# A change to a kernel

A Trainium2 kernel in raw Bass. Each change is traced through the code before it is run; then its result is given, and at the end why.

## The inputs

From the reference program:

~~~python
D_MODEL = 1024
BATCH = 1
SEQ = 256
DEPTH = 2
HEAD_DIM = 64
HGRN_WIDTH = D_MODEL // 4
HGRN_HEADS = HGRN_WIDTH // HEAD_DIM
HGRN_KEY_DIM = HEAD_DIM
HGRN_VAL_DIM = HEAD_DIM
HGRN_KEY_WIDTH = HGRN_HEADS * HGRN_KEY_DIM
HGRN_CHUNK = 64
ATTN_WIDTH = 3 * D_MODEL // 8
ATTN_HEADS = ATTN_WIDTH // HEAD_DIM
DILATED_PAIRS = ((128, 1), (512, 4), (2048, 16))
ATTN_BLOCK = 128
NUM_BUCKETS = 32
MAX_DISTANCE = 2048
SSM_WIDTH = D_MODEL - HGRN_WIDTH - ATTN_WIDTH
SSM_HEADS = SSM_WIDTH // HEAD_DIM
SSM_GROUPS = 2
SSM_STATE = 128
SSM_CONV = 4
SSM_CHUNK = 64
SSM_CONV_CH = SSM_WIDTH + 2 * SSM_GROUPS * SSM_STATE
MIX_WIDTH = HGRN_WIDTH + ATTN_WIDTH + SSM_WIDTH
IN_SIZES = (HGRN_KEY_WIDTH, HGRN_KEY_WIDTH, HGRN_WIDTH, HGRN_WIDTH, ATTN_WIDTH, ATTN_WIDTH, ATTN_WIDTH, SSM_WIDTH, SSM_CONV_CH, SSM_HEADS)
IN_COLS = 2 * HGRN_KEY_WIDTH + 2 * HGRN_WIDTH + 3 * ATTN_WIDTH + SSM_WIDTH + SSM_CONV_CH + SSM_HEADS
PEER_HEADS = 8
PEER_NKEYS = 128
PEER_DKEY = 128
def setup_inputs(seed=0):
    out = dict(first_inputs(seed))
    for name, value in second_inputs(seed + 1).items():
        if name != "x":
            out[name + "_2"] = value
    return out
def setup_inputs(seed=0):
    import zlib
    import numpy as np
    out = dict(_drawn_inputs(seed))
    spreads = {}
    factors = {'hgrn_norm_w': 6.446,
     'q_norm_w': 8.0,
     'k_norm_w': 8.0,
     'rel_bias': 3.554,
     'ssm_d': 5.503,
     'ssm_norm_w': 3.073,
     'ffn_norm_w': 8.0,
     'peer_w_query': 2.682,
     'peer_sub_keys': 2.692,
     'peer_down': 2.978,
     'peer_up': 2.681,
     'norm_mix_2': 4.598,
     'norm_ffn_2': 2.954,
     'norm_final_2': 8.21,
     'rg_conv_b_2': 3.059,
     'rg_b_a_2': 29.031,
     'rg_b_x_2': 22.028,
     'nsa_b_gate_2': 64.0,
     'nsa_pe_k_2': 64.0,
     'nsa_pe_v_2': 64.0}
    for name, (base, spread) in spreads.items():
        noise = np.random.default_rng([zlib.crc32(name.encode()), seed]).standard_normal(out[name].shape)
        drawn = base * np.exp(spread * noise) if base else spread * noise
        out[name] = jnp.asarray(drawn.astype(out[name].dtype))
    for name, factor in factors.items():
        out[name] = (out[name] * factor).astype(out[name].dtype)
    return out
~~~

## The kernel

This version passes the check below. Parts that the changes do not touch are left out, as marked.

~~~python
from contextlib import ExitStack
import numpy as np
import concourse.bass as bass
from concourse import mybir
F32 = mybir.dt.float32
U32 = mybir.dt.uint32
U8 = mybir.dt.uint8
ALU = mybir.AluOpType
ACT = mybir.ActivationFunctionType
AX = mybir.AxisListType
P = 128
T = 256
# ... lines 13 to 17 left out
SLOT = KD * 512
SLOTS = 3
# ... lines 20 to 27 left out
NKEYS = 128
# ... lines 29 to 32 left out
RING = 4
# ... lines 34 to 43 left out
HALF = NKEYS // 2
# ... lines 45 to 47 left out
TILES = TILES0 + TILES1 + TILES2
GBUF = 4
CUT = tuple(HALF + 3 + 31 * n // 20 for n in range(GROUPS))
LATE_TILES = range(HALF, NKEYS, 2)
# ... lines 52 to 60 left out
PAIRS = NKEYS
# ... lines 62 to 71 left out
def buffer_of(layer, i):
    return (i + 2 * layer) % RING
# ... lines 74 to 93 left out
def program(nc, I, out):
    ctx = ExitStack()
    with ctx:
        def sb(n, s, d=F32):
            return ctx.enter_context(nc.sbuf_tensor(n, s, d))
        ring = sb("weight_ring", [P, SLOTS * SLOT])
# ... lines 100 to 119 left out
        picked = sb("choice_by_pair", [P, 2, TILES])
# ... lines 121 to 181 left out
        at4 = Places(HALF * DT_TOK)
# ... lines 183 to 223 left out
        scratch = ring[:, 2 * SLOT:3 * SLOT]
# ... lines 225 to 243 left out
            "mix_turned mix_T key_scores scores_copied"
        ).split()
        stream_names = "step_loaded0 step_loaded1 step_loaded2 step_loaded3 step_used hidden_ready stream_added dve_chain".split()
        peer_names = (
            "gate_bent gate_exp_ready choice_ready choice_turned choice_T "
            "onehots_equal onehots_ready gates_product hidden_kept gated late_gated routing_done pack_ready "
            "pair_dot pair_act pair_weight pair_added pair_rows down_done down_copied back_turned"
        ).split()
        mlp_names = "hidden_act hidden_gated".split()
        late_names = (
            "rg_gates rg_gate_act rg_half rg_tanh rg_root_in rg_root rg_state "
            "cmp_hidden cmp_bias cmp_biased cmp_act cmp_out cmp_copied nsa_scores nsa_biased nsa_negmax nsa_probs "
            "nsa_turned nsa_PT nsa_product nsa_copied nsa_gates nsa_loaded final_out"
        ).split()
        names = front_names + stream_names + peer_names + mlp_names + late_names
        S = {n: ctx.enter_context(nc.semaphore(n)) for n in names}
        block_loaded = [ctx.enter_context(nc.semaphore(f"block_loaded{i}")) for i in range(SLOTS)]
        cols_loaded = ctx.enter_context(nc.semaphore("cols_loaded"))
        params_loaded = ctx.enter_context(nc.semaphore("params_loaded"))
        zeros_ready = ctx.enter_context(nc.semaphore("zeros_ready"))
        first_loaded = ctx.enter_context(nc.semaphore("first_loaded"))
        const_loaded = ctx.enter_context(nc.semaphore("const_loaded"))
        bias_product = ctx.enter_context(nc.semaphore("bias_product"))
        masks_ready = ctx.enter_context(nc.semaphore("masks_ready"))
        bounds_exp = ctx.enter_context(nc.semaphore("bounds_exp"))
        bounds_done = ctx.enter_context(nc.semaphore("bounds_done"))
        bias_ready = ctx.enter_context(nc.semaphore("bias_ready"))
        bias_stored = ctx.enter_context(nc.semaphore("bias_stored"))
        section_done = ctx.enter_context(nc.semaphore("section_done"))
        section_open = ctx.enter_context(nc.semaphore("section_open"))
        section_passed = ctx.enter_context(nc.semaphore("section_passed"))
        pack_moved = ctx.enter_context(nc.semaphore("pack_moved"))
        pair_loaded = [ctx.enter_context(nc.semaphore(f"pair_loaded{i}")) for i in range(GBUF)]
        out_stored = ctx.enter_context(nc.semaphore("out_stored"))
        toep_dram = nc.dram_tensor("distance_bias_scratch", (AH, 384), F32, kind="Internal").ap()
        block = ctx.enter_context(nc.Block())
        def section_end(eng, n):
            eng.drain().then_inc(section_done, 1)
            eng.wait_ge(section_open, n + 1)
            eng.sem_inc(section_passed, 1)
        @block.sync
        def _(sp):
            def block(n, b, load):
                s = slot_of(n, b)
                sp.dma_start(ring[:, s * SLOT:(s + 1) * SLOT], load(b)).then_inc(block_loaded[s], 16)
            def dense(n, load, loaded=SLOTS):
                for b in range(loaded, SECTION_BLOCKS[n]):
                    if b >= SLOTS:
                        sp.wait_ge(S["proj_done"], 2 * (b - SLOTS + 1) + 2 * (b == HYBRID_BLOCKS - 1))
                    block(n, b, load)
            def clear(group):
                for name in group:
                    sp.sem_clear(S[name])
            def mixer_loads():
                sp.dma_start(TOEP, bass.AP(tensor=toep_dram.tensor, offset=0, ap=[[1, P], [384, AH], [1, T]])).then_inc(
                    S["toeplitz_loaded"], 16)
                sp.dma_start(sel[0:SH, :, :], I["c_sel"]).then_inc(S["sel_loaded"], 16)
            def stream(n, steps, load, ahead=None):
                sp.wait_ge(S["proj_done"], 2 * SECTION_BLOCKS[n])
                for r in range(RING):
                    sp.dma_start(ring[:, r * 2048:(r + 1) * 2048], load(r)).then_inc(S[f"step_loaded{r}"], 16)
                if ahead:
                    sp.wait_ge(S["hidden_ready"], 1)
                    sp.wait_ge(S["hidden_act"], 1)
                    sp.wait_ge(S["hidden_gated"], 1)
                    clear(front_names)
                with sp.Fori(1, steps // RING) as it:
                    for r in range(RING):
                        sp.wait_ge(S["step_used"], it * RING + (r - RING + 1))
                        sp.dma_start(ring[:, r * 2048:(r + 1) * 2048], load(it * RING + r)).then_inc(
                            S[f"step_loaded{r}"], 16)
                if ahead:
                    for b in range(SLOTS):
                        sp.wait_ge(S["step_used"], steps - 2 if b == 0 else steps + 3)
                        block(n + 1, b, ahead)
            def peer(l, load, ahead):
                last_in_slot = {slot_of(l, b): b for b in range(HYBRID_BLOCKS)}
                for i in range(PAIRS):
                    r = buffer_of(l, i)
                    if i < RING:
# ... lines 324 to 332 stand in the diff
                        clear(front_names[:len(front_names) // 2])
                    if i == PAIRS // 2 + 20:
                        clear(front_names[len(front_names) // 2:])
                sp.wait_ge(S["late_gated"], NKEYS - 1 - CUT[0])
                sp.wait_ge(S["pair_added"], TILES - GBUF)
                for b in range(SLOTS):
                    if b:
                        sp.wait_ge(S["step_used"], PAIRS // 2 - 4 + 2 * b)
                    block(l + 1, b, ahead)
            def section_clear(n, group):
                sp.wait_ge(section_done, n * 4 + 4)
                sp.sem_inc(section_passed, 1)
                clear(group)
                sp.drain().then_inc(section_open, 1)
            hybrid_block = [lambda b: I["dense_h"][0, b], lambda b: I["dense_h"][1, b]]
            sp.dma_start(X[:], I["x"].rearrange("b (t p) d -> p (b t) d", p=P)).then_inc(first_loaded, 16)
            sp.dma_start(ident[:], I["c_ident"]).then_inc(first_loaded, 16)
            block(0, 0, hybrid_block[0])
            for dst, name in ((lball, "lower_bounds_in"), (arena[:, 30300:31324].rearrange("p (l t) -> p l t", t=P), "c_masks"),
                              (causal, "c_causal"), (anti, "c_anti"), (iota, "c_iota")):
                sp.dma_start(dst[:], I[name]).then_inc(const_loaded, 16)
            sp.dma_start(arena[0:NUM_BUCKETS + 1, 31600:31600 + AH], I["rel_bias_aug"]).then_inc(const_loaded, 16)
            sp.dma_start(arena[0:NUM_BUCKETS + 1, 31700:31700 + 384], I["c_bucket"]).then_inc(const_loaded, 16)
            block(0, 1, hybrid_block[0])
            block(0, 2, hybrid_block[0])
            sp.wait_ge(bias_ready, 1)
            sp.dma_start(toep_dram, arena[0:AH, 32200:32200 + 384]).then_inc(bias_stored, 16)
            sp.wait_ge(bias_stored, 16)
            rg_block = lambda b: I["dense_rg"][b]
            nsa_block = lambda b: I["dense_nsa"][b]
            mixer_loads()
            dense(0, hybrid_block[0])
            peer(0, lambda i: I["experts"][0, i], hybrid_block[1])
            section_clear(0, stream_names + peer_names)
            mixer_loads()
            dense(1, hybrid_block[1])
            peer(1, lambda i: I["experts"][1, i], rg_block)
            section_clear(1, stream_names)
            for dst, name in ((ncol, "cols_nsa"), (nrow, "rows_nsa"), (ZC[:, :, 2, 0:32], "pe_nsa"), (W2[0:64], "w2_nsa"), (dcon, "c_distance"),
                              (valid, "c_valid")):
                src = I[name].partition_broadcast(P) if name == "rows_nsa" else I[name]
                sp.dma_start(dst, src).then_inc(S["nsa_loaded"], 16)
            dense(2, rg_block)
            stream(2, STEPS_MLP, lambda i: I["mlp"][0, i], nsa_block)
            section_clear(2, stream_names + mlp_names)
            dense(3, nsa_block)
            stream(3, STEPS_MLP, lambda i: I["mlp"][1, i])
            y = out["y"].rearrange("b (t p) d -> p (b t) d", p=P)
            for tt in range(TT):
                sp.wait_ge(S["final_out"], tt + 1)
                sp.dma_start(y[:, tt, :], XN[:, tt, :]).then_inc(out_stored, 16)
            sp.wait_ge(out_stored, 16 * TT)
        @block.tensor
        def _(pe):
            mm = nc.tensor.matmul
            section = [0]
            def turn(o, i, n=P):
                return nc.tensor.transpose(o, i, ident[0:n, 0:n])
            def norm(count):
                for _ in range(16):
                    mm(bank[1][:, 0:P], ident[:], ident[:], start=True, stop=True)
                for tt in range(TT):
                    pe.wait_ge(S["norm_scaled"], count * TT + tt + 1)
                    for kq in range(2):
                        for k in range(4):
                            last = turn(bank[tt * 2 + kq][:, k * P:(k + 1) * P],
                                        XN[:, tt, (kq * 4 + k) * P:(kq * 4 + k + 1) * P])
                        last.then_inc(S["norm_turned"], 1)
            def turn_rows(src, turned):
                for tt in range(TT):
                    for kq in range(2):
                        for k in range(4):
                            last = turn(bank[tt * 2 + kq][:, k * P:(k + 1) * P],
                                        src[:, tt, (kq * 4 + k) * P:(kq * 4 + k + 1) * P])
                        last.then_inc(turned, 1)
            def blk(b):
                s = slot_of(section[0], b)
                pe.wait_ge(block_loaded[s], 16 * loads_until(section[0], b))
                if b >= 2:
                    pe.wait_ge(S["proj_out_act"], b - 1)
                    pe.wait_ge(S["proj_out_dve"], b - 1)
                return ring[:, s * SLOT:(s + 1) * SLOT].rearrange("p (k n) -> p k n", k=KD)
# ... lines 415 to 423 left out
            def out_rows(first):
                w = [blk(first), blk(first + 1)]
                for tt in range(TT):
                    for c in range(2):
                        for k in range(KD):
                            last = mm(bank[4 + 2 * ((first + c) % 2) + tt][:], HT[:, k, tt * P:(tt + 1) * P], w[c][:, k, :],
                                      start=k == 0, stop=k == KD - 1)
                        last.then_inc(S["proj_done"], 1)
            def out_halves(first, src, ready):
                w = [blk(first), blk(first + 1)]
                for k0 in (0, KD // 2):
                    pe.wait_ge(ready, k0 + KD // 2)
                    for tt in range(TT):
                        for c in range(2):
                            for k in range(k0, k0 + KD // 2):
                                last = mm(bank[4 + 2 * ((first + c) % 2) + tt][:], src[:, k, tt * P:(tt + 1) * P], w[c][:, k, :],
# ... lines 440 to 442 left out
            def columns(b, tiles=4, small=0, between={}):
                w = blk(b)
                for j in range(tiles + bool(small)):
                    m = P if j < tiles else small
# ... lines 447 to 453 left out
            def stream(steps):
                outs = [bank[4 + o] for o in range(4)]
                def up(i, r):
                    pe.wait_ge(S[f"step_loaded{r}"], i * (16 // RING) + 16 if isinstance(i, int) else i * 4 + 16)
                    for k in range(KD):
                        last = mm(bank[r % 2][:, 0:T], ring[:, r * 2048 + k * P:r * 2048 + (k + 1) * P], HT[:, k, :],
                                  start=k == 0, stop=k == KD - 1)
                    last.then_inc(S["hidden_ready"], 1)
                def down(i, r, first=False, final=False):
                    pe.wait_ge(S["hidden_gated"], i + (r + 1))
                    for o in range(4):
                        last = mm(outs[o][:], act_c[:, r, (o // 2) * P:(o // 2 + 1) * P],
                                  ring[:, r * 2048 + 1024 + (o % 2) * 512:r * 2048 + 1024 + (o % 2 + 1) * 512],
                                  start=first, stop=final)
                        if final or o == 3:
                            last.then_inc(S["step_used"], 1)
                up(0, 0)
                up(0, 1)
                for r in range(RING):
                    down(0, r, first=r == 0)
                    up(RING if r + 2 >= RING else 0, (r + 2) % RING)
                with pe.Fori(1, steps // RING - 1) as it:
                    for r in range(RING):
                        down(it * RING, r)
                        up(it * RING + (RING if r + 2 >= RING else 0), (r + 2) % RING)
                i = steps - RING
                for r in range(RING):
                    down(i, r, final=r == RING - 1)
                    if r + 2 < RING:
                        up(i, r + 2)
            pe.wait_ge(first_loaded, 32)
            def hybrid(l):
# ... lines 486 to 601 left out
                columns(2, tiles=3, small=SH, between={(1, 3): lambda: level(1), (2, 0): lambda: level(2), (2, 3): lambda: level(3),
# ... lines 603 to 689 left out
            def peer(l):
                def hidden(s):
                    i, r = s // 2, buffer_of(l, s // 2)
                    pe.wait_ge(S[f"step_loaded{r}"], 16 * (i // RING + 1))
                    pe.wait_ge(S["hidden_kept"], kept(s - 3) if s >= 3 else 2)
                    w = ring[:, r * 2048 + (s % 2) * 1024:r * 2048 + (s % 2 + 1) * 1024]
# ... lines 696 to 707 left out
                def back(s):
                    i = NKEYS // 2 + s // 2
                    r = buffer_of(l, i)
                    pe.wait_ge(S[f"step_loaded{r}"], 16 * (i // RING + 1))
                    w = ring[:, r * 2048 + (s % 2) * 1024:r * 2048 + (s % 2 + 1) * 1024]
# ... lines 713 to 715 left out
                    if s % 2:
                        last.then_inc(S["step_used"], 1)
# ... lines 718 to 725 left out
                for s in range(CHOICE_AT, HALF):
                    hidden(s)
                for s in range(HALF, NKEYS):
# ... lines 729 to 748 left out
                pe.wait_ge(S["step_used"], PAIRS // 2)
                pe.sem_inc(S["down_done"], 1)
                pe.wait_ge(S["pair_added"], TILES)
# ... lines 752 to 812 left out
            w1 = ring[:, 0:SLOT].rearrange("p (w r n) -> p w r n", w=2, r=32)
# ... lines 814 to 890 left out
        def _(pool):
            for l in range(DEPTH):
# ... lines 893 to 897 left out
                for j in range(TILES):
# ... lines 899 to 902 left out
                    if GBUF < j <= GBUF + 16:
                        h = j - GBUF - 1
                        pool.dma_start(picked[8 * h:8 * h + 8, :, TILES0 + TILES1:TILES],
# ... lines 906 to 910 left out
                    pool.indirect_dma_start(PAIR[:, j % GBUF, :], None, I["expert_rows"],
# ... lines 912 to 916 left out
        def _(act):
# ... lines 918 to 931 left out
            act.dma_start(pcols[:], I["cols_h"].rearrange("l p c -> p l c")).then_inc(cols_loaded, 16)
            for l in range(DEPTH):
                act.dma_start(prows[:, l, :], I["rows_h"][l].partition_broadcast(P)).then_inc(params_loaded, 16)
            act.dma_start(pdts[:, :, 0:2], I["dts_h"].rearrange("l h c -> h l c")).then_inc(params_loaded, 16)
            act.dma_start(subks[:], I["subk_h"].rearrange("l p n -> p l n")).then_inc(params_loaded, 16)
            act.dma_start(rcol[:], I["cols_rg"]).then_inc(params_loaded, 16)
            act.wait_ge(first_loaded, 32)
            def hybrid(l):
# ... lines 940 to 979 left out
                    for tt in range(TT):
                        A(PR[:, h, tt * P:tt * P + (tt + 1) * P], score_bank(h)[:, tt * P:tt * P + (tt + 1) * P], ACT.Exp,
                          bias=stat[:, 80 + 2 * h + tt:81 + 2 * h + tt],
                          accum_out=stat[:, 96 + 2 * h + tt:97 + 2 * h + tt]).then_inc(S["att_probs"], 1)
                def turned_probs(h):
                    act.wait_ge(S["att_turned"], h + 1)
                    A(PT[:, h, :, :].rearrange("p a b -> p (a b)"), bank[h % 2][:, 0:384], ACT.Copy).then_inc(
                        S["att_PT"], 1)
                for h in range(4):
                    probs(h)
                turned_probs(0)
                act.wait_ge(S["ssm_mean"], 1)
                A(YST[:, 4:8], YST[:, 0:4], ACT.Sqrt).then_inc(S["ssm_root"], 1)
                probs(4)
                turned_probs(1)
                probs(5)
                for h in range(2, AH):
                    turned_probs(h)
                act.wait_ge(S["mix_turned"], 5)
                A(HT[:, 2:5, P:T], bank[1][:, 0:384].rearrange("p (k t) -> p k t", k=3), ACT.Copy).then_inc(S["mix_T"], 1)
                norm_added()
                for b in (9, 10):
                    out_half(b, QT[:, (b - 9) * 4:(b - 9) * 4 + 2, :].rearrange("p a b -> p (a b)"))
                for m in range(8):
                    act.wait_ge(S["key_scores"], m + 1)
                    tt, h0, c = ROUTE_ORDER[m // 4], m // 2 % 2 * 4, m % 2
                    A(S1[tt].rearrange("p (h c) n -> p h c n", c=2)[:, h0:h0 + 4, c, :],
                      bank[tt * 4 + m % 4][:].rearrange("p (h n) -> p h n", h=4), ACT.Copy).then_inc(S["scores_copied"], 1)
                act.wait_ge(S["scores_copied"], 8)
                act.sem_inc(S["hidden_kept"], 2)
                act.wait_ge(S["pair_rows"], 1)
                for q in range(4):
                    A(GX[:, q // 2, (q % 2) * 512:(q % 2 + 1) * 512], bank[4 + q][:], ACT.Copy).then_inc(S["pair_rows"], 1)
                def hidden(s):
                    g = gated_before(s)
                    act.wait_ge(S["hidden_ready"], s + 1)
                    if g:
                        if s - 3 > CUT[0]:
                            act.wait_ge(S["late_gated"], s - 3 - CUT[0])
                        A(LATE[:, s % 3, 0:g], bank[s % 3][:, 0:g], ACT.Gelu_apprx_tanh).then_inc(S["hidden_kept"], 1)
                    if g < DT_TOK:
                        A(HACT[:, s, g:DT_TOK], bank[s % 3][:, g:DT_TOK], ACT.Gelu_apprx_tanh).then_inc(S["hidden_kept"], 1)
                def gates_ahead(n):
                    act.wait_ge(S["gated"], n + 1)
                    A(HACT[:, CUT[n] + 1:NKEYS, GROUP * n:GROUP * (n + 1)],
                      bank[3 + n % 5][:].rearrange("p (t n) -> p n t", t=GROUP)[:, CUT[n] + 1:NKEYS, :], ACT.Copy).then_inc(
                          S["hidden_kept"], 1)
                def weigh_onehots(n):
                    act.wait_ge(S["onehots_equal"], 2 * (n + 1))
                    for j in range(GROUP):
                        A(OH2[:, n % 3, j, :], OH2[:, n % 3, j, :], ACT.Copy,
                          scale=IT[:, 2, GROUP * n + j:GROUP * n + j + 1]).then_inc(S["onehots_ready"], 1)
                def pair(j):
                    act.wait_ge(S["pair_dot"], j + 1)
                    u = j % 6
                    A(cpair[:, u:u + 1], adot[:, u:u + 1], ACT.Gelu_apprx_tanh).then_inc(S["pair_act"], 1)
                    act.wait_ge(S["pair_act"], j + 1)
                    A(cpair[:, u:u + 1], cpair[:, u:u + 1], ACT.Copy, scale=picked[:, 1, j:j + 1]).then_inc(S["pair_weight"], 1)
                j = 0
                for s in range(HALF):
                    if s in EXP_AT:
                        n = EXP_AT.index(s)
                        act.wait_ge(S["gate_bent"], n + 1)
                        A(CAND[:, ROUTE_ORDER[n], :, 0:16], TS[:, ROUTE_ORDER[n], :, :], ACT.Exp).then_inc(S["gate_exp_ready"], 1)
                    if s in EARLY_PAIR_AT:
                        pair(j)
                        j += 1
                    if s == CHOICE_AT:
                        for w in range(3):
                            act.wait_ge(S["choice_turned"], w + 1)
                            A(IT[:, w, :], bank[3 + w][:, 0:DT_TOK], ACT.Copy).then_inc(S["choice_T"], 1)
                    hidden(s)
                act.wait_ge(S["routing_done"], 1)
                for s in range(HALF, NKEYS):
                    hidden(s)
                    for n in range(GROUPS):
                        if CUT[n] == s - 1:
                            gates_ahead(n)
                    if s < HALF + 3:
                        weigh_onehots(s - HALF)
                    for n in range(3, GROUPS):
                        if CUT[n - 3] + 2 == s:
                            weigh_onehots(n)
# ... lines 1063 to 1069 stand in the diff
                            A(GX[0:TILES2, 0, q * 512:(q + 1) * 512], bank[2 + q][0:TILES2, :], ACT.Copy).then_inc(S["pair_rows"], 1)
                    if j == LATE_ROWS_PAIR + 14:
                        act.wait_ge(S["pair_rows"], 9)
                        for q in range(2):
                            A(GX[:, 0, q * 512:(q + 1) * 512], bank[2 + q][:], ACT.Copy).then_inc(S["pair_rows"], 1)
                    pair(j)
                    j += 1
                act.wait_ge(S["down_done"], 1)
                for q in range(2):
                    A(OT[:, 2 * q:2 * q + 2, :].rearrange("p a b -> p (a b)"), bank[4 + q][:, 0:2 * DT_TOK], ACT.Copy).then_inc(
                        S["down_copied"], 1)
            def stream_act(steps, func):
                with act.Fori(0, steps // RING) as it:
                    for r in range(RING):
                        act.wait_ge(S["hidden_ready"], it * RING + (r + 1))
                        A(act_g[:, r % 2, :], bank[r % 2][:, 0:T], func).then_inc(S["hidden_act"], 1)
            for l in range(DEPTH):
                hybrid(l)
                section_end(act, l)
            norm(0)
            act.wait_ge(S["dt_bent"], 1)
            A(rt[:, 1, :], rt[:, 0, :], ACT.Exp).then_inc(S["dt_exp"], 1)
            act.sem_inc(S["proj_out_act"], 2)
            def gelu_half(b, tiles):
                for half in range(2):
                    act.wait_ge(S["proj_done"], 2 * b + 1 + half)
                    last = A(YG[:, tiles + 2 * half:tiles + 2 * half + 2, :].rearrange("p a b -> p (a b)"),
                             bank[4 + 2 * (b % 2) + half][:], ACT.Gelu_apprx_tanh)
                last.then_inc(S["proj_out_act"], 1)
            gelu_half(2, 0)
            act.wait_ge(S["rg_half"], 1)
            for c in range(KD):
                act.wait_ge(S["rg_gates"], c + 1)
                for g, dst in enumerate((RG_R, RG_I)):
                    A(dst[:, c, :], bank[c % 4][:, g * T:(g + 1) * T], ACT.Sigmoid,
                      bias=rcol[:, 56 + 8 * g + c:57 + 8 * g + c]).then_inc(S["rg_gate_act"], 1)
                act.wait_ge(S["rg_gate_act"], 2 * c + 2)
                A(RG_T[:, c, :], RG_R[:, c, :], ACT.Tanh, scale=rt[:, 7, c:c + 1]).then_inc(S["rg_tanh"], 1)
            act.sem_inc(S["proj_out_act"], 1)
            for q in range(2):
                act.wait_ge(S["rg_root_in"], q + 1)
                A(RG_V[:, 4 * q:4 * q + 4, :], RG_V[:, 4 * q:4 * q + 4, :], ACT.Sqrt).then_inc(S["rg_root"], 1)
            gelu_half(4, 4)
            norm_added()
            stream_act(STEPS_MLP, ACT.Relu)
            section_end(act, DEPTH)
            norm(0)
            for b in range(2):
                out_half(b, Q8[:, 4 * b:4 * b + 2, :].rearrange("p a b -> p (a b)"), scale=HD ** -0.5)
            out_half(2, ZC[:, 0, 0:2, :].rearrange("p a b -> p (a b)"))
            for b in (3, 4):
                act.wait_ge(S["proj_done"], 2 * b + 1)
                A(VS[:, b - 3, :, :, 0:HD].rearrange("p t g d -> p (t g) d"), bank[b - 3][:].rearrange("p (n d) -> p n d", d=HD), ACT.Copy)
                A((KS[:, 0:2, :] if b == 3 else KW[:, 0:2, NC:NC + T]), bank[4 + 2 * (b % 2)][:].rearrange("p (g t) -> p g t", g=2),
                  ACT.Copy).then_inc(S["proj_out_act"], 1)
            act.wait_ge(S["nsa_gates"], 2)
            A(GATE, GATE, ACT.Sigmoid).then_inc(S["gate_exp"], 1)
            act.wait_ge(S["gate_exp"], 1)
            act.sem_inc(S["proj_out_act"], 1)
            act.wait_ge(S["cmp_biased"], 1)
            for w in range(2):
                for half in range(2):
                    x = 2 * w + half
                    A(HID[0:64, w, half, :], bank[x][0:64, 0:30], ACT.Gelu_apprx_tanh, bias=CBIAS[0:64, x:x + 1]).then_inc(S["cmp_act"], 1)
            act.wait_ge(S["cmp_act"], 4)
            act.sem_inc(S["proj_out_act"], 1)
            def nsa_PT(h):
                act.wait_ge(S["nsa_turned"], h + 1)
                if h >= 2:
                    act.wait_ge(S["nsa_product"], h - 1)
                for br in range(2):
                    A(PTN[:, h % 2, br * 512:br * 512 + 384], bank[4 + br][:, 0:384], ACT.Copy)
                    last = A(PTN[0:NC, h % 2, br * 512 + 384:br * 512 + 512], bank[4 + br][0:NC, 384:512], ACT.Copy)
                last.then_inc(S["nsa_PT"], 1)
            for h in range(NH):
                act.wait_ge(S["nsa_negmax"], h + 1)
                s, m = SB[:, h % 3, :], stat[:, 32 + 16 * (h % 3):48 + 16 * (h % 3)]
                for n, (c0, c1) in enumerate(((0, 128), (128, 384), (399, 527), (527, 783), (384, 399), (783, 798))):
                    last = A(s[:, c0:c1], s[:, c0:c1], ACT.Exp, bias=m[:, n:n + 1])
                last.then_inc(S["nsa_probs"], 1)
# ... lines 1150 to 1156 left out
        def _(dve):
# ... lines 1158 to 1176 left out
            def norm_added(first, weights):
                for tt in range(TT):
                    for c in range(2):
                        dve.wait_ge(S["proj_done"], 2 * first + 2 * tt + c + 1)
                        V.tensor_tensor(X[:, tt, c * 512:(c + 1) * 512], X[:, tt, c * 512:(c + 1) * 512],
                                        bank[4 + 2 * ((first + c) % 2) + tt][:], ALU.add).then_inc(S["out_added"], 1)
# ... lines 1183 to 1212 left out
            def hybrid(l):
# ... lines 1214 to 1463 left out
                def dot(j):
                    n = len(range(j % GBUF, TILES, GBUF)) * l
# ... lines 1466 to 1481 left out
                def tiles(count):
                    nonlocal j
                    for _ in range(count):
                        dot(j)
                        if j:
                            weigh(j - 1)
                        j += 1
# ... lines 1489 to 1525 left out
                    for b in range(PH):
                        add(V.match_replace(cand[:, b, :], TS[:, a, b, 0:8], cand[:, b, :], -3.0e38))
                    sync()
                    tile()
                    for b in range(PH):
                        add(V.max(TS[:, a, b, 8:16], cand[:, b, :]))
                    sync()
                    for b in range(PH):
                        add(V.max_index(pos[:, a, b, 8:16], TS[:, a, b, 8:16], cand[:, b, :]))
                    sync()
                    top, share = SST[:, 8 * a:8 * a + 8], stat[:, 32 + 8 * a:40 + 8 * a]
                    link(V.tensor_copy(top, TS[:, a, :, 0:1].rearrange("p a b -> p (a b)")))
                    V.tensor_tensor(TS[:, a], TS[:, a], bc(top.unsqueeze(2), [P, PH, 16]), ALU.subtract).then_inc(S["gate_bent"], 1)
                    tile()
                    add(V.tensor_single_scalar(PA[:, a].bitcast(U32), pos[:, a], 4, ALU.logical_shift_right))
                    add(V.tensor_single_scalar(PB[:, a].bitcast(U32), pos[:, a], 15, ALU.bitwise_and))
                    sync()
                    add(V.tensor_copy(PAF[:, a], PA[:, a].bitcast(U32)))
                    add(V.tensor_copy(PBF[:, a], PB[:, a].bitcast(U32)))
                    sync()
                    add(V.tensor_scalar(PA[:, a].bitcast(U32), pos[:, a], 2, 3, ALU.logical_shift_right, ALU.bitwise_and))
                    add(V.tensor_scalar(PB[:, a], PAF[:, a], -float(WIDE), 0.0, ALU.add, ALU.max))
                    sync()
                    add(V.tensor_copy(N1[:, a], PA[:, a].bitcast(U32)))
                    add(V.tensor_single_scalar(N2[:, a], PAF[:, a], float(WIDE), ALU.is_ge))
                    add(V.scalar_tensor_tensor(PAF[:, a], PB[:, a], 3.0, PAF[:, a], ALU.mult, ALU.add))
                    sync()
                    link(V.tensor_tensor(N1[:, a], N1[:, a], N2[:, a], ALU.mult))
                    add(V.scalar_tensor_tensor(PBF[:, a], N1[:, a], -4.0, PBF[:, a], ALU.mult, ALU.add))
                    add(V.tensor_tensor(PAF[:, a], PAF[:, a], N1[:, a], ALU.add))
                    sync()
                    iv = I16F[:, a, :, :].rearrange("p (h c) k -> p h c k", c=2)
                    for c, (pf, n) in enumerate(((PAF, N1), (PBF, N2))):
                        link(V.tensor_tensor(EQ[a], bc(iota[:, 0:16].unsqueeze(1).unsqueeze(1), [P, PH, 16, 16]),
                                             bc(pf[:, a].unsqueeze(3), [P, PH, 16, 16]), ALU.is_equal))
                        link(V.tensor_tensor(EQ[a], EQ[a], bc(iv[:, :, c, :].unsqueeze(2), [P, PH, 16, 16]), ALU.mult))
                        done = 3 * ROUTE_ORDER.index(a) + c + 1
                        V.tensor_reduce(n[:, a], EQ[a], AX.X, ALU.add).then_inc(S["choice_ready"], 1)
                        dve.wait_ge(S["choice_ready"], done)
                    dve.wait_ge(S["gate_exp_ready"], ROUTE_ORDER.index(a) + 1)
                    ge = CAND[:, a, :, 0:16]
                    link(V.tensor_reduce(top, ge, AX.X, ALU.add))
                    link(V.reciprocal(share, top))
                    V.tensor_tensor(TS[:, a], ge, bc(share.unsqueeze(2), [P, PH, 16]), ALU.mult).then_inc(S["choice_ready"], 1)
                    dve.wait_ge(S["choice_ready"], 3 * ROUTE_ORDER.index(a) + 3)
                dve.wait_ge(S["scores_copied"], 4)
                route(1, lambda: None)
                link(V.scalar_tensor_tensor(pack[:, 1, :], N1[:, 1, :, :].rearrange("p a b -> p (a b)"), float(NKEYS),
                                            N2[:, 1, :, :].rearrange("p a b -> p (a b)"), ALU.mult, ALU.add))
                link(V.tensor_scalar(pack[:, 0, :].bitcast(U32), pack[:, 1, :], pcol[:, COLS - 1:COLS], None, ALU.add))
                link(V.tensor_copy(pack[:, 1, :], TS[:, 1, :, :].rearrange("p a b -> p (a b)")))
                dve.sem_inc(S["pack_ready"], 1)
                dve.wait_ge(S["scores_copied"], 8)
                dve.wait_ge(S["pair_rows"], 5)
                spots = iter(ROUTE_TILES)
                route(0, lambda: tiles(next(spots)))
                tiles(3)
                dve.wait_ge(S["choice_T"], 3)
                dve.sem_inc(S["routing_done"], 1)
                def onehots(n):
                    if n >= 3:
                        dve.wait_ge(S["gates_product"], n - 2)
                    it = IT[:, :, GROUP * n:GROUP * (n + 1)].unsqueeze(3)
                    V.tensor_tensor(OH1[:, n % 3, :, :], bc(iota[:].unsqueeze(1), [P, GROUP, P]), bc(it[:, 0], [P, GROUP, P]),
                                    ALU.is_equal).then_inc(S["onehots_equal"], 1)
                    V.tensor_tensor(OH2[:, n % 3, :, :], bc(iota[:].unsqueeze(1), [P, GROUP, P]), bc(it[:, 1], [P, GROUP, P]),
                                    ALU.is_equal).then_inc(S["onehots_equal"], 1)
                def keep(n):
                    c = CUT[n] + 1
                    dve.wait_ge(S["gates_product"], n + 1)
                    dve.wait_ge(S["hidden_kept"], kept(CUT[n]))
                    h = HACT[:, 0:c, GROUP * n:GROUP * (n + 1)]
                    V.tensor_tensor(h, h, bank[3 + n % 5][:].rearrange("p (t n) -> p n t", t=GROUP)[:, 0:c, :], ALU.mult).then_inc(
                        S["gated"], 1)
                def late(s):
                    g = gated_before(s)
                    dve.wait_ge(S["hidden_kept"], put_by(s))
                    V.tensor_tensor(HACT[:, s, 0:g], LATE[:, s % 3, 0:g], HACT[:, s, 0:g], ALU.mult).then_inc(S["late_gated"], 1)
                onehots(0)
                tiles(1)
# ... lines 1606 to 1612 stand in the diff
                    for n in range(GROUPS):
                        if CUT[n] == s:
                            keep(n)
                            if n + 3 < GROUPS:
                                onehots(n + 3)
                    if s in LATE_TILES:
                        tiles(1)
                tiles(TILES - j)
                weigh(TILES - 1)
                dve.wait_ge(S["down_done"], 1)
                for q in range(2, 4):
                    V.tensor_copy(OT[:, 2 * q:2 * q + 2, :].rearrange("p a b -> p (a b)"), bank[4 + q][:, 0:2 * DT_TOK]).then_inc(
                        S["down_copied"], 1)
                for tt in range(TT):
                    dve.wait_ge(S["back_turned"], tt + 1)
                    for q in range(2):
                        V.tensor_tensor(X[:, tt, q * 512:(q + 1) * 512], X[:, tt, q * 512:(q + 1) * 512], bank[2 * tt + q][:],
                                        ALU.add).then_inc(S["stream_added"], 1)
            def stream_dve(steps, gated):
                with dve.Fori(0, steps // RING) as it:
                    for r in range(RING):
                        dve.wait_ge(S["hidden_act"], it * RING + (r + 1))
                        g = act_g[:, r % 2, :]
                        V.tensor_tensor(act_c[:, r, :], g, WT[:, bass.ds(it * RING + r, 1), :].rearrange("p a b -> p (a b)") if gated else g,
                                        ALU.mult).then_inc(S["hidden_gated"], 1)
                for o in range(4):
                    dve.wait_ge(S["step_used"], steps + o)
                    tt, c0 = o // 2, (o % 2) * 512
                    V.tensor_tensor(X[:, tt, c0:c0 + 512], X[:, tt, c0:c0 + 512], bank[4 + o][:], ALU.add).then_inc(
                        S["stream_added"], 1)
            for l in range(DEPTH):
                chain.n = 0
                hybrid(l)
                section_end(dve, l)
            chain.n = 0
            lam = rcol[:, 72:80]
            link(V.tensor_scalar(rt[:, 2, :], lam, -1.0, None, ALU.mult))
            V.tensor_tensor(rt[:, 0, :], lam, rt[:, 2, :], ALU.min).then_inc(S["dt_bent"], 1)
            norm(0, rcol[:, 0:8])
            rw = rcol[:, 16:48].rearrange("p (c j) -> p c j", j=4)
            for n in range(4):
                b, half = n // 2, n % 2
                dve.wait_ge(S["proj_done"], n + 1)
                xb = bank[4 + 2 * b + half][:].rearrange("p (c t) -> p c t", c=2)
                for c in range(2):
                    k = 2 * n + c
                    add(V.tensor_scalar(XR[:, k, :], xb[:, c, :], rw[:, k, 3:4], rcol[:, 48 + k:49 + k], ALU.mult, ALU.add))
                sync()
                for j in (1, 2, 3):
                    for c in range(2):
                        k = 2 * n + c
                        add(V.scalar_tensor_tensor(XR[:, k, j:T], xb[:, c, 0:T - j], rw[:, k, 3 - j:4 - j], XR[:, k, j:T],
                                                   ALU.mult, ALU.add))
                    sync()
                dve.sem_inc(S["conv_done"], 1)
                if half:
                    dve.sem_inc(S["proj_out_dve"], 1)
                if n == 1:
                    dve.wait_ge(S["dt_exp"], 1)
                    log1p_exp(rt[:, 2, :], rt[:, 1, :], rt[:, 3, :], rt[:, 4, :], rt[:, 5, :], rt[:, 6, :], rt[:, 0, :])
                    V.tensor_scalar(rt[:, 7, :], rt[:, 0, :], -4.0, None, ALU.mult).then_inc(S["rg_half"], 1)
            dve.sem_inc(S["proj_out_dve"], 3)
            halves = lambda v: [v[:, 4 * q:4 * q + 4, :].rearrange("p a b -> p (a b)") for q in range(2)]
            th, root, a_, i_, x_, rec = (halves(v) for v in (RG_T, RG_V, RG_A, RG_I, XR, RG_R))
            def gated_input(q):
                dve.wait_ge(S["rg_gate_act"], KD * (q + 1))
                add(V.tensor_tensor(i_[q], i_[q], x_[q], ALU.mult))
                dve.wait_ge(S["rg_tanh"], 4 * (q + 1))
                V.tensor_scalar(root[q], th[q], -1.0, 0.0, ALU.mult, ALU.max).then_inc(S["rg_root_in"], 1)
                link(V.tensor_scalar(rec[q], th[q], -1.0, 1.0, ALU.mult, ALU.add))
            def decays(q):
                add(V.scalar_tensor_tensor(a_[q], th[q], 1.0, rec[q], ALU.add, ALU.mult))
                link(V.tensor_tensor(i_[q], i_[q], rec[q], ALU.mult))
            def states(q):
                dve.wait_ge(S["rg_root"], q + 1)
                link(V.scalar_tensor_tensor(i_[q], root[q], 2.0, i_[q], ALU.mult, ALU.mult))
                for c in range(4 * q, 4 * q + 4):
                    add(V.tensor_tensor_scan(RG_V[:, c, :], RG_A[:, c, :], RG_I[:, c, :], 0.0, ALU.mult, ALU.add))
                sync()
                dve.wait_ge(S["proj_out_act"], (3, 5)[q])
# ... lines 1693 to 1834 left out
def layouts(a):
# ... lines 1836 to 1851 left out
    m["experts"] = np.concatenate([pairs(down), pairs(up)], 1)
# ... lines 1853 to 1881 left out
~~~

## The check

Each version is built for the chip and then run in the instruction-level simulator with its race detector on. The run must end, and the outputs must be finite and agree with the reference within bounds. A version can fail by a data race, a semaphore race, a deadlock, NaN or inf, wrong values, a read of memory that it has not written, or a refusal by the build. The simulator fills memory that was never written with NaN and refuses most reads of bytes that still belong to an earlier tile. The race detector takes semaphore waits and drains, with what follows from them, as order. Queue order serves between TensorE's matmuls and transposes, except in the row-tile case below; on another engine it does not order a compute instruction's write after an earlier compute instruction's read, whatever the distance. It also counts as data races, when nothing orders them, two engines on one PSUM bank and 32-partition quadrant, reads included; two matmuls from different row tiles of one tiling mode into one bank and quadrant; and two Pool instructions in which different Q7 cores both read or both write the same 16 partitions, the cores being counted from each operand's start partition. A wait on an engine's compute instruction covers its earlier compute instructions. Most reads of SBUF or PSUM bytes last written under another tensor's name are refused, padding included.

## Change 1, to the kernel above

~~~diff
--- before.py
+++ after.py
@@ -324,9 +324,10 @@
                         sp.wait_ge(S["proj_done"], 2 * last_in_slot[r // 2] + 2)
                     elif i < PAIRS // 2 + RING:
                         sp.wait_ge(S["hidden_ready"], 2 * (i - RING + 1))
-                    else:
+                    elif i % 2 == 0:
                         sp.wait_ge(S["step_used"], i - RING + 1 - PAIRS // 2)
-                    sp.dma_start(ring[:, r * 2048:(r + 1) * 2048], load(i)).then_inc(S[f"step_loaded{r}"], 16)
+                    if i < PAIRS // 2 + RING or i % 2 == 0:
+                        sp.dma_start(ring[:, r * 2048:(r + 1) * 2048], load(i)).then_inc(S[f"step_loaded{r}"], 16)
                     if i == PAIRS // 2 + 16:
                         sp.wait_ge(S["hidden_kept"], kept(NKEYS - 1))
                         sp.wait_ge(S["gated"], GROUPS)
@@ -1063,7 +1064,14 @@
                     if s < HALF + 2 or s - 2 in LATE_TILES:
                         pair(j)
                         j += 1
+                block_i = PAIRS // 2 + RING + 1
+                first = j
                 while j < TILES:
+                    while block_i < PAIRS and block_i - RING - PAIRS // 2 <= (j - first) * 62 // (TILES - first):
+                        r = buffer_of(l, block_i)
+                        act.wait_ge(S["step_used"], block_i - RING + 1 - PAIRS // 2)
+                        act.dma_start(ring[:, r * 2048:(r + 1) * 2048], I["experts"][l, block_i]).then_inc(S[f"step_loaded{r}"], 16)
+                        block_i += 2
                     if j == LATE_ROWS_PAIR:
                         act.wait_ge(S["pair_rows"], 6)
                         for q in range(2):
@@ -1606,7 +1614,6 @@
                 onehots(1)
                 tiles(1)
                 onehots(2)
-                tiles(2)
                 for s in range(HALF, NKEYS):
                     if s > CUT[0]:
                         late(s)
~~~

### Trace

1. The hunks, in order.
 - SP `peer`: for `i >= PAIRS // 2 + RING` = 68, only even `i` waits on `step_used` and loads. Odd `i` from 69 to 127 are no longer issued on SP. Touches `ring` buffers `buffer_of(l, i)` and `step_loaded{r}`.
 - ACT, tail of its `peer` code: `block_i` starts at 64 + 4 + 1 = 69 and advances by 2. Inside `while j < TILES`, ACT waits on `step_used` and issues the odd loads.
 - DVE: `tiles(2)` after `onehots(2)` is removed, so two dots and two weighs move later. Touches `pair_dot`, `pair_weight`, `pair_added`, `adot`, `cpair`.

2. Ring loads, values. For l = 0, i = 69 gives r = 1, and for l = 1 it gives r = 3; odd `i` always takes an odd buffer. The wait is `block_i - RING + 1 - PAIRS // 2` = 2 for 69, 32 for 99 and 60 for 127, the same values SP used. `back(s)` waits `step_loaded{r}` >= 16 * (i // RING + 1), and its last matmul for the block increments `step_used`. So `step_used` >= 2 means block 65 was loaded and consumed, and block 69 may overwrite r = 1. Question: can two loads share a semaphore in flight? Load 69 is issued only after PE saw load 65 complete, so each odd `step_loaded` holds one load at a time. `I["experts"][l, block_i]` is the same source as the SP lambda, and ACT is an HWDGE issuer. Data and counts are in order.

3. Does ACT finish issuing before it leaves the loop? At the last trip j = TILES - 1, and the bound `(j - first) * 62 // (TILES - first)` is 62 * (N - 1) // N with N = TILES - first. Block 127 needs 127 - 4 - 64 = 59 <= that bound. For N >= 21, 62 - ceil(62 / N) is at least 59. `TILES` is left out, so N cannot be formed exactly; this stays open but does not come first.

4. SP's end: `block(l + 1, 1)` waits `step_used` >= 62 and block 2 waits 64. 62 means the back of block 125 is done, which covers the ACT-issued load of 125. SP need not have issued it itself. The reuse of the ring is ordered by that count.

5. DVE, removed `tiles(2)`. Let R be the dots made in `route(0, lambda: tiles(next(spots)))`. Then come `tiles(3)`, `tiles(1)`, `tiles(1)` and, before the change, `tiles(2)`: R + 7 dots before the loop, now R + 5. In the loop `if s in LATE_TILES: tiles(1)` runs at s = 64, 66, 68, and so on. The tile stands after `late(s)` and after any `keep(n)` of that s.

6. ACT's matching side. Let E be the pairs from `EARLY_PAIR_AT` (left out). In the second loop `if s < HALF + 2 or s - 2 in LATE_TILES: pair(j)` fires at s = 64, 65, 66, 68, 70, and so on. After s = 66 ACT has made E + 3 pairs, and s = 67 adds none, as 65 is not in `LATE_TILES`. `pair(j)` opens with `act.wait_ge(S["pair_dot"], j + 1)`, so the pair at s = 66 needs `pair_dot` >= E + 3.

7. Can E be bounded without its line? `tiles` runs `dot(j)` then `weigh(j - 1)`. The body of `weigh` is left out, but it consumes the `cpair` value that ACT writes last in `pair(j - 1)`, with `pair_weight` as its increment; a race-free passing version needs that wait.
 `CUT[0]` = 64 + 3 = 67. ACT at s = 68 runs `gates_ahead(0)`, since `CUT[n] == s - 1`, and it waits `gated` >= 1. That increment comes from DVE `keep(0)` at s = 67, after the tiles at 64 and 66.
 Before the change the tile at s = 66 has index R + 8, and its `weigh(R + 7)` needs R + 8 pairs. ACT has only E + 3 pairs at that point, so the passing kernel requires E + 3 >= R + 8, that is E >= R + 5. E = R + 5 is also what makes the two pairs at 64 and 65 catch up with R + 7 dots.

8. The same place after the change. DVE's dots before `keep(0)`: R + 5, plus one at s = 64 and one at s = 66, giving R + 7. ACT's pair at s = 66 waits for `pair_dot` >= E + 3 >= R + 8. The eighth dot past R is the tile at s = 68.
 Can DVE reach it? At s = 67 `keep(0)` waits `dve.wait_ge(S["hidden_kept"], kept(CUT[n]))` with `CUT[0]` = 67, and it reads `HACT[:, 0:68, ...]`, row 67 included. Row 67 is written by ACT `hidden(67)`, which on ACT's in-order queue follows the pair at s = 66. Even past that, `late(68)` stands before the tile at 68 and waits `put_by(68)`, ACT's `gates_ahead(0)` behind `hidden(68)`.

9. The cycle: ACT waits in `pair` at s = 66 for dot R + 8; DVE waits in `keep(0)` for ACT `hidden(67)`. No other code increments `pair_dot`: the remaining `tiles(TILES - j)` comes after the loop on DVE. `hidden_kept` comes only from ACT here. PE and Pool can supply neither.

10. Could an earlier wait stop it sooner? ACT at s = 66 needs `onehots_equal` >= 6 from `onehots(2)`; DVE reaches it after R + 5 dots, whose last weigh needs R + 4 pairs, fewer than E. The pairs at s = 64 and 65 need E + 1 and E + 2 dots; with E = R + 5 the DVE tiles at 64 and 66 give R + 6 and R + 7, since no `late` runs until s = 68. So the stop falls at s = 66; a larger E would stop ACT earlier with the same cycle.

11. Ranking. The moved odd loads keep their counts and order as far as shown. The dropped `tiles(2)` puts DVE two dots behind a schedule in which ACT may not pass s = 66 without dot R + 8. This holds on every schedule in layer 0, before ACT reaches its new DMA code. The forecast is a hang.

Verdict before the run: it deadlocks (chance of passing: 4 in 100).

### Result

The version deadlocked.

~~~text
DeadlockException: Deadlock detected!
simulate(): machine quiescent with 56 timeline(s) still parked — deadlock:
  core 0 I-10778: parked on SemWait { wait: SyncWait { sync_type: semaphore, id: 181, ant_name: Some("pair_dot"), wait_mode: sem_ge_imm, wait_value: Some(16), wait_reg: None }, receive_overhead_ns: 8 }
  core 0 I-14211: parked on SemWait { wait: SyncWait { sync_type: semaphore, id: 176, ant_name: Some("hidden_kept"), wait_mode: sem_ge_imm, wait_value: Some(70), wait_reg: None }, receive_overhead_ns: 7 }
[cut]
~~~

## Trying a fix

Steps 8 and 9 found this. `pair_dot` 16 is ACT's pair at s = 66, so E = 13 and R = 8; `hidden_kept` 70, 2 + 68, fits DVE's `keep(0)`. The rest is cut. The removed `tiles(2)` is the fault; the odd loads stay on ACT.

~~~diff
--- before.py
+++ after.py
@@ -1615,4 +1615,5 @@
                 tiles(1)
                 onehots(2)
+                tiles(2)
                 for s in range(HALF, NKEYS):
                     if s > CUT[0]:
~~~

With `tiles(2)` back, DVE makes dot 16 at s = 66 before `keep(0)`, as the passing kernel does, so ACT reaches `hidden(67)`. The remaining risk is ACT's new loop, which the hang hid: a `step_used` wait could close a cycle with a left-out PE wait on `pair_rows`, and too small a `TILES` would leave an odd block unissued. The load counts and the ring reuse look ordered, so passing is likelier than not. Chance of passing: 82 in 100.

The patched version passed the check.

The pass confirms that putting `tiles(2)` back cures the hang and that ACT's odd loads run with it; it was not run on a chip. It gives up the DVE part of the change. ACT's pair schedule, quoted in step 6, is another place to mend.

"E = 13" is not shown: E = 14 with a stop at s = 65 also fits. "dot 16 at s = 66" is wrong: with R = 8 it comes at s = 64.

## Why change 1 failed

The deciding rule is in the code: in-order queues plus these waits. The dots that DVE makes before `keep(0)`, those of the loop tiles at s = 64 and 66 included, must cover every pair that ACT takes ahead of the row that `keep(0)` needs. The removed line had kept DVE two dots further ahead, so the loop closed no cycle. A chip would hang too: the Trainium skill's page "Debugging Trainium Hangs" lists an unsatisfiable set of semaphore waits among the usual causes of hangs. Not run on one.

The trace in hindsight. The forecast was right. Steps 7 to 9 decided it. The printed lines name no engine: PE's `hidden(70)` waits for `kept(67)` as `keep(0)` does, so the line at 70 may be PE's; the cycle is the same.

Step 7 inferred the wait inside `weigh`, whose body is left out, and `kept` is left out too; the printed values agree with both. Step 3 rested on the unprinted `TILES`; the hang did not reach that code. The patched version keeps the same ACT load code and passes, which settles that doubt for its own schedule. The run showed no second fault.

To carry over. When work is removed from one engine's schedule or moved later in it, recount the producer and consumer totals at each loop trip, before every wait that points back at the consumer's later instructions.
